# A change to a kernel

A Trainium2 kernel in raw Bass. Each change is traced through the code before it is run; then its result is given, and at the end why.

## The inputs

From the reference program:

~~~python
D_MODEL = 1024
BATCH = 1
SEQ = 512
DEPTH = 2
EPS = 1e-6
DA_HEADS = 8
DA_QK_DIM = 64
DA_V_DIM = 2 * DA_QK_DIM
DA_WIDTH = DA_HEADS * DA_V_DIM
Q_BLOCK = 128
ML_HEADS = 4
ML_QK_DIM = 128
ML_V_DIM = 256
ML_WIDTH = ML_HEADS * ML_V_DIM
ML_CHUNK = 128
CONV_WIDTH = 4
SG_GROUPS = 8
SG_CHUNK = 128
SG_WIDTH = 2 * D_MODEL
SG_GROUP_DIM = SG_WIDTH // SG_GROUPS
EVEN_SIZES = (
    DA_HEADS * 2 * DA_QK_DIM,
    DA_HEADS * 2 * DA_QK_DIM,
    DA_WIDTH,
    DA_WIDTH,
    2 * ML_HEADS * ML_QK_DIM,
    ML_WIDTH,
    ML_HEADS,
    ML_HEADS,
    ML_WIDTH,
    ML_WIDTH,
)
EVEN_IN = sum(EVEN_SIZES)
ODD_SIZES = (SG_WIDTH, SG_WIDTH, SG_WIDTH)
ODD_IN = sum(ODD_SIZES)
DEPTH_2 = 1
N_META = 16
CONV_WIDTH_2 = 3
D_CONV = D_MODEL
CONV_GROUPS = 16
SB_HEAD_DIM = 64
SB_HEADS = 16
D_ATTN = SB_HEADS * SB_HEAD_DIM
N_BRANCH = 2
D_IN = 3 * D_CONV + 3 * D_ATTN + N_BRANCH * D_MODEL
D_FF = 2816
RMS_EPS = 1e-6
_drawn_inputs = setup_inputs
def setup_inputs(seed=0):
    out = dict(first_inputs(seed))
    for name, value in second_inputs(seed + 1).items():
        if name != "x":
            out[name + "_2"] = value
    return out
def setup_inputs(seed=0):
    import zlib
    import numpy as np
    out = dict(_drawn_inputs(seed))
    spreads = {}
    factors = {'l0_b_igate': 64.0,
     'l0_conv_b': 3.16,
     'l0_lambda_q2': 5.565,
     'l0_lambda_k2': 27.493,
     'b_gate_2': 8.0,
     'l0_lambda_q1': 64.0,
     'l0_lambda_k1': 64.0}
    for name, (base, spread) in spreads.items():
        noise = np.random.default_rng([zlib.crc32(name.encode()), seed]).standard_normal(out[name].shape)
        drawn = base * np.exp(spread * noise) if base else spread * noise
        out[name] = __import__('jax').numpy.asarray(drawn.astype(out[name].dtype))
    for name, factor in factors.items():
        out[name] = (out[name] * factor).astype(out[name].dtype)
    return out
~~~

## The kernel

This version passes the check below. Parts that the changes do not touch are left out, as marked.

~~~python
import math
from contextlib import ExitStack
import concourse.bass as bass
from concourse import mybir
ALU = mybir.AluOpType
ACT = mybir.ActivationFunctionType
F32 = mybir.dt.float32
F32R = mybir.dt.float32r
BF16 = mybir.dt.bfloat16
AX_X = mybir.AxisListType.X
P = 128
EPS = 1e-6
# ... lines 13 to 19 left out
def need(eng, sem, n):
    if not (isinstance(n, int) and n <= 0):
        eng.wait_ge(sem, n)
class Chain:
    def __init__(self, eng, sem):
        self.eng, self.sem, self.base, self.n = eng, sem, 0, 0
# ... lines 26 to 29 left out
    def loop(self, it, per):
        self.start, self.per = self.base + self.n, per
        self.base, self.n = self.start + per * it, 0
    def done(self, rounds):
        assert self.n == self.per, (self.n, self.per)
        self.base, self.n = self.start + self.per * rounds, 0
# ... lines 36 to 41 left out
):
    _, T, D = x.shape
    KD = D // P
    NT = T // P
    NM = meta_tokens_2.shape[0]
    TF = NM + T
    MA = 4
    A0 = NM - MA
    TA = TF - A0
    QD = l0_lambda_q1.shape[0]
# ... lines 52 to 54 left out
    KF = w_down_2.shape[1] // P
    HS = D // QD
    KW2 = conv_w_mix_2.shape[1]
    NP = KD
    SG = l1_w_spatial.shape[0]
# ... lines 60 to 88 left out
    for r, rows in enumerate(ROWS):
        at = 0
# ... lines 91 to 95 left out
    with ExitStack() as ctx:
# ... lines 97 to 105 left out
        def sb(reg, name, shape, dt=F32):
            n = 2 if dt == BF16 else 4
            for s in shape[1:]:
                n *= s
            t = nc.alloc_sbuf_tensor_at(name, shape, dt, offset=reg[1])
            reg[1] += (n + 31) // 32 * 32
            assert reg[1] <= reg[2] + 31, (name, reg)
            return t
        def again(reg, skip=0):
            return [reg[0], reg[0] + skip, reg[2]]
        const = region(4960 + 4 * P + 64 + 4 * NM)
        ident = sb(const, "ident", [P, P])
        ones = sb(const, "ones", [P, P])
        ident_b = sb(const, "ident_b", [P, P], BF16)
        mask_le = sb(const, "mask_le", [P, P], BF16)
        mask_lt = sb(const, "mask_lt", [P, P], BF16)
        mask_ge = sb(const, "mask_ge", [P, P], BF16)
        mask_meta = sb(const, "mask_meta", [MA, NM], BF16)
        cols = [sb(const, f"cols{r}", [P, n]) for r, n in enumerate(nrows)]
        half = sb(const, "half", [P, 8])
        ones_r = sb(const, "ones_r", [P, P], F32R)
# ... lines 127 to 132 stand in the diff
        gda = sb(const, "gda", [P, 1])
        gml = sb(const, "gml", [P, 2])
        bif = sb(const, "bif", [HM, 2])
        ms = sb(const, "ms", [P, 8])
        rstd = sb(const, "rstd", [P, 8])
        mx = sb(const, "mx", [P, 2])
# ... lines 139 to 164 left out
        w_ = again(W)
# ... lines 166 to 192 left out
        w_ = again(W)
# ... lines 194 to 196 left out
        vtok = sb(w_, "vtok", [P, 2, NT, P])
        tz = sb(w_, "tz", [P, T])
        zs = sb(w_, "zs", [P, 2, T])
        pr = sb(w_, "pr", [P, 2, T])
# ... lines 201 to 207 left out
        w_ = again(W)
        def turns(*tensors):
            at, ends, made = w_[1], [], []
            for name, shape, *dt in tensors:
                r = [at, at, W[2]]
                made.append(sb(r, name, shape, *dt))
                ends.append(r[1])
            w_[1] = max(ends)
            return made
# ... lines 217 to 236 left out
        w_ = again(W, NORM_BYTES)
# ... lines 238 to 255 left out
        c_hi = sb(X_, "c_hi", [P, KD, TA], F32R)
        c_lo = sb(X_, "c_lo", [P, KD, TA], F32R)
        X_ = again(X)
        m_hi = sb(X_, "m_hi", [P, KD, TA], F32R)
        m_lo = sb(X_, "m_lo", [P, KD, TA], F32R)
        ybufm = sb(again(A), "ybufm", [P, KD, TF])
# ... lines 262 to 285 stand in the diff
        f_c = sb(w_, "f_c", [P, 2, T])
        f_g = sb(w_, "f_g", [P, 2, T])
        f_hi = sb(w_, "f_hi", [P, 2, T], F32R)
        f_lo = sb(w_, "f_lo", [P, 2, T], F32R)
        ob = sb(again(A), "ob", [P, NT, D])
        def bank(name, n=1):
# ... lines 292 to 301 stand in the diff
        hi_done = sem("hi_done")
        lo_done = sem("lo_done")
        tile_done = sem("tile_done")
        act_chain = sem("act_chain")
        dve_chain = sem("dve_chain")
        S = sems("setup", "rows_in first_in meta_in zeros consts ones turned copied lam_step")
        N = sems("norm", "squared taken added summed mean power diag spread copied scaled rounded split residual")
        G = sems("gates", "copied moved_f step")
        DA = sems("diff", "qk v vturned vtok tanh zs scores nmax exp probs turned probsT pv square o sums mean power "
                          "diag spread y yhi ylo")
        ML = sems("mlstm", "conv_in conv silu_t qk v vturned vtok kturned ktok rows spread dmask enm products weights "
                           "update state den num tanh_o h square sums mean power diag spread_r tanh_z zs y yhi "
                           "ylo")
        SV = sems("spatial", "loaded masked turned half gelu sums mean power")
        SU = sems("gating", "gelu tanh z scaled mixed y yhi ylo")
        MX = sems("mix", "half q k v b c x g conv vturned vtok z log w a turned probsT pv o ychi yclo pc "
# ... lines 318 to 320 left out
        META_STEP = {name: i + 1 for i, name in enumerate(
# ... lines 322 to 328 left out
        MIX_COLS = (3 * D, 4 * D, 5 * D, 0, D, 2 * D, 6 * D, 7 * D)
        HALF = [slice(0, TA // 2), slice(TA // 2, TA)]
        FULL = [slice(0, TF // 2), slice(TF // 2, TF)]
        HN, FN = TA // 2, TF // 2
        ROUND_O = ((), (), (), (), (), (0, 1), (2, 3), (4, 5, 6))
        COPIED = (4, 5, 6, 7)
        def added(q):
            return (KD + 1) * q
        DOWN_ORDER = [KD - 2, KD - 1] + list(range(KD - 2))
        def weight_tile(w, c, r0=0):
            return w[r0:r0 + KD * P, bass.ds(c, P)].rearrange("(k p) n -> p k n", p=P)
        def column(name, k=0):
            r, at = col[name]
            return cols[r][:, bass.ds(at + k, 1)]
# ... lines 343 to 393 left out
                             ob[:, :, k * P:(k + 1) * P]).then_inc(out_stored, 16)
            sp.wait_ge(out_stored, 16 * KD)
# ... lines 396 to 402 stand in the diff
                pool.affine_select(out=m[:], in_=m[:], compare_op=ALU.not_equal, fill=1.0, base=0,
                                   pattern=[[-1, P]], channel_multiplier=1)
            pool.affine_select(out=mask_le[:], in_=mask_le[:], compare_op=ALU.is_ge, fill=MASKED, base=0,
                               pattern=[[-1, P]], channel_multiplier=1)
            pool.affine_select(out=mask_lt[:], in_=mask_lt[:], compare_op=ALU.is_ge, fill=MASKED, base=-1,
                               pattern=[[-1, P]], channel_multiplier=1)
# ... lines 409 to 415 stand in the diff
                    pool.dma_start(vrow[a:a + src.shape[0], r, :], src).then_inc(S["rows_in"], 16)
            pool.dma_start(mt[:, :], meta_tokens_2).then_inc(S["meta_in"], 16)
            def power(mean, done, n, meta=0):
                pool.wait_ge(mean, n)
                if meta:
                    pool.tensor_tensor(rstd[0:meta, NT:NT + 1], ms[0:meta, NT:NT + 1], half[0:meta, 0:1], ALU.pow)
                pool.tensor_tensor(rstd[:, 0:NT], ms[:, 0:NT], half[:, 0:NT], ALU.pow).then_inc(done, 1)
            def sum_squares(q, c0):
                pool.memset(acc[:], 0.0).then_inc(N["added"], 1)
                for k in range(KD):
                    pool.wait_ge(N["squared"], KD * q + k + 1)
                    pool.wait_ge(N["added"], added(q) + k + 1)
                    pool.tensor_tensor(acc[:, c0:TF], acc[:, c0:TF], sq[:, k % 2, c0:TF], ALU.add).then_inc(N["added"], 1)
            pool.wait_ge(S["ones"], 1)
# ... lines 430 to 442 left out
            pool.affine_select(out=wsp[:], in_=wsp[:], compare_op=ALU.is_ge, fill=0.0, base=0,
                               pattern=[[0, SG], [-1, P]], channel_multiplier=1).then_inc(SV["masked"], 1)
# ... lines 445 to 450 left out
        def _(act):
            link = Chain(act, act_chain)
            def split(n, it=0, per=0):
# ... lines 454 to 456 left out
                act.activation(w_hi[:, slot], raw[:, slot], ACT.Copy).then_inc(hi_done, 1)
# ... lines 458 to 560 left out
            def ml_head(hd, tail=True):
# ... lines 562 to 586 left out
                for c in range(NT):
                    ch = slice(c * P, (c + 1) * P)
                    ins = act.activation(m_kd[:, 1, c, :], zz[:, 0, ch], ACT.Exp,
                                         bias=acol[:, c, bass.ds(hd, 1)])
# ... lines 591 to 612 left out
            def project(tile0, q, rounds):
                with act.Fori(0, rounds) as i:
                    for f in range(2):
# ... lines 616 to 620 left out
                        act.activation(ybuf[:, bass.ds(i * 2 + f, 1), NM:TF], pj[:, f:f + 1, :],
                                       ACT.Copy).then_inc(N["taken"], 1)
# ... lines 623 to 639 left out
            def round_y(f):
                act.wait_ge(SU["y"], f + 1)
                act.activation(s_hi[:, bass.ds(f, 1), :], yb[:].unsqueeze(1), ACT.Copy).then_inc(SU["yhi"], 1)
            def uz(f, i, c, prev=True):
# ... lines 644 to 650 left out
                act.activation(zt[:], pj[:, (U_0 + c + 1) % 2, :], ACT.Tanh, scale=0.5).then_inc(SU["tanh"], 1)
# ... lines 652 to 656 left out
            round_y(2 * KD - 1)
            project(R_0, 3, KD // 2)
# ... lines 659 to 689 stand in the diff
                    ins, done = act.activation(cb[:, HALF[hf]], pj[:, hf, 0:HN], ACT.Copy), "b"
                elif t == 4:
                    ins, done = act.activation(cc[:, HALF[hf]], pj[:, hf, 0:HN], ACT.Copy), "c"
                else:
                    g = t - 6
                    ins = act.activation(gates[:, g, bass.ds(p, 1), HALF[hf]], pj[:, hf:hf + 1, 0:HN], ACT.Tanh,
                                         scale=0.5, bias=hbg[:, bass.ds(p + g * KD, 1)])
                    done = "g"
                ins.then_inc(MX[done], 1)
            def round_o(k):
                act.wait_ge(MX["yclo"], KD)
                act.wait_ge(MX["meta_step"], META_STEP["out"])
                act.wait_ge(MX["o"], k + 1)
# ... lines 703 to 711 stand in the diff
                            act.wait_ge(MX["half"], p * 8 + (t + 1))
# ... lines 713 to 720 stand in the diff
                    if kind == "in" and t != 5:
                        finished(P_0 + t, p, 8)
                        take(t, p, par, 1, not prev2)
                    if kind == "conv":
                        for k in ROUND_O[t]:
# ... lines 726 to 741 stand in the diff
            finished(P_0 + 8 * NP - 1)
            for k in range(KD):
# ... lines 744 to 751 stand in the diff
                act.wait_ge(MX["pa"], 3 * f + 3)
                if f == 0:
                    finished(C_0 + KD - 1)
                act.activation(m_hi[:, f, :], gates[:, 1, f, :], ACT.Copy).then_inc(MX["mhi"], 1)
            for f in range(KD):
                split(W_0 + f + AHEAD)
                for hf in range(2):
                    if hf == 0:
                        act.wait_ge(MX["half"], 8 * NP + 2 * KD + f + 1)
# ... lines 761 to 767 left out
                    ins.then_inc(N["squared"] if hf else MX["meta"], 1)
# ... lines 769 to 772 left out
            def up(f, i, c, first=False):
# ... lines 774 to 777 left out
                for hf in range(2):
# ... lines 779 to 782 left out
                    act.activation(f_u[:, par, HALF[hf]], pj[:, hf, 0:HN], ACT.Copy).then_inc(FF["u"], 1)
# ... lines 784 to 791 left out
            def round_f(k, c):
# ... lines 793 to 795 left out
                act.activation(f_hi[:, c % 2, :], yf[:, bass.ds(k, 1), :].rearrange("p a t -> p (a t)"),
                               ACT.Copy).then_inc(FF["yhi"], 1)
# ... lines 798 to 820 left out
        def _(pe):
# ... lines 822 to 904 left out
            def scores(hd, qt, par):
# ... lines 906 to 911 left out
                for c in range(2):
                    r = slice(c * QD, (c + 1) * QD)
                    ins = pe.matmul(zz[:, c, 0:n], qT[r, par, qt * P:n], kT[r, par, 0:n], start=False, stop=True,
                                    skip_group_check=True)
# ... lines 916 to 994 left out
            def ml_head(hd, tail=True):
# ... lines 996 to 1019 left out
                for c in range(NT):
                    ins = pe.matmul(zz[:, 0, c * P:(c + 1) * P], ident_b[:], mask_ge[:], start=False, stop=(c == NT - 1),
                                    skip_group_check=True)
# ... lines 1023 to 1093 left out
            def v_first():
# ... lines 1095 to 1097 left out
                for k in range(KD):
                    pe.wait_ge(N["split"], KD + k + 1)
                    for t in range(NT):
                        dst = pj[:, t // 2, (t % 2) * 2 * P:(t % 2 + 1) * 2 * P]
# ... lines 1102 to 1104 left out
                        pe.matmul(dst, x_lo[:, k, tok], w_hi[:, slot:slot + 2, k, :], start=False, stop=False,
                                  skip_group_check=True)
# ... lines 1107 to 1111 left out
            def v_unit(c, i):
# ... lines 1113 to 1115 left out
                for t in range(NT):
                    dst = pj[:, t // 2, (t % 2) * 2 * P:(t % 2 + 1) * 2 * P]
# ... lines 1118 to 1165 left out
            def halves(n, it, per, half_done, hi, lo, at, width, free, ready=None, middle=None):
# ... lines 1167 to 1175 left out
                for hf in range(2):
# ... lines 1177 to 1179 left out
                    tok = slice(at + hf * width, at + (hf + 1) * width)
                    dst = pj[:, hf, 0:width]
                    for k in range(KD):
                        pe.matmul(dst, w_hi[:, slot, k, :], hi[:, k, tok], start=(k == 0), stop=False)
# ... lines 1184 to 1219 stand in the diff
                        if kind == "conv":
                            if t:
                                pe.wait_ge(MX["pc"], 2 * t - 1 + hf)
                            else:
                                pe.wait_ge(MX["g"], 4 * NP - 1 + hf)
# ... lines 1225 to 1227 left out
                        elif t == 7:
                            pe.wait_ge(MX["g"], p * 4 + (hf + 1))
                        else:
                            pe.wait_ge(MX["qkvbcx"[t - 1]], p * 2 + (hf + 1))
# ... lines 1232 to 1242 stand in the diff
                        at, width = (0, FN) if t in (1, 2) else (A0, HN)
                        halves(P_0 + t, p, 8, MX["half"], x_hi, x_lo, at, width, free, ready=ready,
                               middle=turn_v if t == 3 else None)
                    else:
# ... lines 1247 to 1264 stand in the diff
                    pe.wait_ge(MX["vtok"], NP)
                    pe.matmul(aux[0:MA, 0, 0:HS * NM], ident_b[0:MA, 0:MA],
                              mask_meta[:].unsqueeze(1).to_broadcast([MA, HS, NM]), start=True, stop=True)
                    for odd in range(2):
                        if odd:
                            ins.then_inc(MX["meta_step"], 1)
                            pe.wait_ge(MX["meta_step"], META_STEP["even"])
                        for hh, p, r in heads[odd::2]:
                            ins = pe.matmul(aux[0:MA, 0, hh * NM:(hh + 1) * NM], s_qm[r, p, :], s_km[r, p, :],
                                            start=False, stop=(hh == HS - 1), skip_group_check=True)
# ... lines 1275 to 1288 stand in the diff
            pair(1, 1, prev2=False)
            with pe.Fori(0, NP // 2 - 1) as i:
# ... lines 1291 to 1302 stand in the diff
                    if f:
                        pe.wait_ge(MX["pa"], 3 * f - 2 + hf)
# ... lines 1305 to 1308 left out
            for f in range(KD):
                def free(hf):
                    if f == 0:
                        pe.wait_ge(MX["pa"], 3 * KD - 2 + hf)
                    elif hf == 0:
                        pe.wait_ge(MX["meta"], f)
# ... lines 1315 to 1340 left out
            def down(n, i, c):
# ... lines 1342 to 1344 left out
                first, last = isinstance(n, int) and n == 0, isinstance(n, int) and n == KF - 1
# ... lines 1346 to 1371 left out
        def _(dve):
# ... lines 1373 to 1515 left out
            def copy_turned(hd, qt):
                j = hd * NT + qt
                dve.wait_ge(DA["turned"], j + 1)
                need(dve, DA["pv"], j)
                dve.tensor_copy(paT[:, 0:qt + 1, :].rearrange("p a b -> p (a b)"),
                                tt[:, 0, 0:(qt + 1) * P]).then_inc(DA["probsT"], 1)
# ... lines 1522 to 1560 left out
                        dve.tensor_copy(vtok[:, par].rearrange("p a b -> p (a b)"), aux[:, 0, :]).then_inc(DA["vtok"], 1)
# ... lines 1562 to 1715 left out
            dve.tensor_scalar(ms[:, 0:NT], vsum[:], 1.0 / (2 * D), EPS, ALU.mult, ALU.add).then_inc(SV["mean"], 1)
# ... lines 1717 to 1722 left out
            def rest_y(f):
                dve.wait_ge(SU["yhi"], f + 1)
                dve.tensor_tensor(s_lo[:, bass.ds(f, 1), :], yb[:].unsqueeze(1), s_hi[:, bass.ds(f, 1), :].bitcast(F32),
                                  ALU.subtract).then_inc(SU["ylo"], 1)
            def uz(f, i, c, prev=True):
# ... lines 1728 to 1730 left out
                dve.tensor_tensor(gvs[:, c // 2], gv[:, bass.ds(f, 1), :, :].rearrange("p a t n -> p (a t) n"),
                                  rstd[:, 0:NT].unsqueeze(2).to_broadcast([P, NT, P]), ALU.mult).then_inc(SU["scaled"], 1)
# ... lines 1733 to 1754 left out
            mean_squares(4, NM)
            scale_x(4, 2, "pre2", 0, TF)
# ... lines 1757 to 1779 stand in the diff
                                         ALU.add, ALU.mult).then_inc(done, 1)
            def meta_queries(t):
                if t == 1:
                    dve.wait_ge(MX["meta_step"], META_STEP["logs"])
                    mz = aux[0:MA, 0, 0:HS * NM]
# ... lines 1785 to 1811 stand in the diff
                        split(C_0 + t + AHEAD)
                        for hf in range(2):
                            if hf == 0:
                                dve.wait_ge(MX["half"], 8 * NP + t + 1)
# ... lines 1816 to 1821 stand in the diff
                        continue
                    split(P_0 + t + AHEAD, p, 8)
                    if t == 2:
                        dve.wait_ge(MX["q"], p * 2 + 1)
                        dve.wait_ge(MX["k"], p * 2 + 1)
                        dve.tensor_copy(s_qm[:, bass.ds(p, 1), :], s_q[:, par:par + 1, 0:MA])
                        dve.tensor_copy(s_km[:, bass.ds(p, 1), :], s_k[:, par:par + 1, 0:NM])
# ... lines 1829 to 1837 stand in the diff
                            dve.wait_ge(MX["c"], p * 2 + (hf + 1))
                            if hf == 0:
                                dve.wait_ge(MX["half"], p * 8 + 6)
                            else:
# ... lines 1842 to 1847 stand in the diff
                                               ALU.mult))
                        for j in range(KW2 - 1):
                            link(dve.scalar_tensor_tensor(cv[:], cx[:, j:j + TA], column("cw2", p + j * KD), cv[:],
                                                          ALU.mult, ALU.add))
# ... lines 1852 to 1854 left out
            def rest_o(k):
                dve.wait_ge(MX["ahi"], k + 1)
                dve.tensor_tensor(a_lo[:, k, :], oT[:, k, :], a_hi[:, k, :].bitcast(F32),
                                  ALU.subtract).then_inc(MX["alo"], 1)
            def rest_conv(k):
                dve.wait_ge(MX["ychi"], k + 1)
                dve.tensor_tensor(c_lo[:, k, :], yc[:, k, :], c_hi[:, k, :].bitcast(F32),
                                  ALU.subtract).then_inc(MX["yclo"], 1)
# ... lines 1863 to 1878 stand in the diff
                dve.wait_ge(MX["mhi"], f + 1)
                dve.tensor_tensor(m_lo[:, f, :], gates[:, 1, f, :], m_hi[:, f, :].bitcast(F32),
                                  ALU.subtract).then_inc(MX["mlo"], 1)
            for f in range(KD):
                split(A_0 + f + AHEAD)
                for hf in range(2):
                    if hf == 0:
                        dve.wait_ge(MX["half"], 8 * NP + KD + f + 1)
# ... lines 1887 to 1892 left out
                dve.tensor_tensor(gates[:, 1, f, :], gates[:, 1, f, :], gates[:, 0, f, :], ALU.add).then_inc(MX["pa"], 1)
# ... lines 1894 to 1978 left out
~~~

## The check

Each version is built for the chip and then run in the instruction-level simulator with its race detector on. The run must end, and the outputs must be finite and agree with the reference within bounds. A version can fail by a data race, a semaphore race, a deadlock, NaN or inf, wrong values, a read of memory that it has not written, or a refusal by the build. The simulator fills memory that was never written with NaN and refuses most reads of bytes that still belong to an earlier tile. The race detector takes semaphore waits and drains, with what follows from them, as order. Queue order serves between TensorE's matmuls and transposes, except in the row-tile case below; on another engine it does not order a compute instruction's write after an earlier compute instruction's read, whatever the distance. It also counts as data races, when nothing orders them, two engines on one PSUM bank and 32-partition quadrant, reads included; two matmuls from different row tiles of one tiling mode into one bank and quadrant; and two Pool instructions in which different Q7 cores both read or both write the same 16 partitions, the cores being counted from each operand's start partition. A wait on an engine's compute instruction covers its earlier compute instructions. Most reads of SBUF or PSUM bytes last written under another tensor's name are refused, padding included.

## Change 1, to the kernel above

~~~diff
--- before.py
+++ after.py
@@ -127,6 +127,7 @@
         rs_hi = sb(const, "rs_hi", [P, NT], F32R)
         rs_lo = sb(const, "rs_lo", [P, NT], F32R)
         dgm = sb(const, "dgm", [NM, NM])
+        own_head = sb(const, "own_head", [2 * NM, P])
         lamd = sb(const, "lamd", [1, 2])
         lame = sb(const, "lame", [P, 2])
         lam = sb(const, "lam", [P, 1])
@@ -262,24 +263,23 @@
         w_ = again(W)
         s_q = sb(w_, "s_q", [P, 2, TA])
         s_k = sb(w_, "s_k", [P, 2, TF])
-        s_v = sb(w_, "s_v", [P, TF])
+        s_v = sb(w_, "s_v", [P, NM + TF])
         s_vt = sb(w_, "s_vt", [P, 2, NT, P])
-        s_vm = sb(w_, "s_vm", [NM, NP, P])
+        s_vm = sb(w_, "s_vm", [2 * NM, NP, P])
+        s_vmp = sb(w_, "s_vmp", [2 * NM, 2, P])
         s_qm = sb(w_, "s_qm", [P, NP, MA])
         s_km = sb(w_, "s_km", [P, NP, NM])
         cb = sb(w_, "cb", [P, TA])
-        cc = sb(w_, "cc", [P, TA])
+        cc, cv = turns(("cc", [P, TA]), ("cv", [P, TA]))
         cx = sb(w_, "cx", [P, TA + KW2 - 1])
-        cv = sb(w_, "cv", [P, TA])
-        s_e = sb(w_, "s_e", [P, TF])
-        s_c = sb(w_, "s_c", [P, TF])
-        s_a = sb(w_, "s_a", [P, TF])
-        s_aT = sb(w_, "s_aT", [P, NT, P])
-        s_aTm = sb(w_, "s_aTm", [NM, P])
-        s_vmp = sb(w_, "s_vmp", [NM, 2, P])
+        s_e = sb(w_, "s_e", [P, 2, TF])
+        s_a = sb(w_, "s_a", [P, 2, T])
+        s_zm = sb(w_, "s_zm", [P, 2, NM])
+        s_am = sb(w_, "s_am", [P, 2, NM])
+        s_aT = sb(w_, "s_aT", [P, 2, NT, P])
+        s_aTm = sb(w_, "s_aTm", [2 * NM, P])
         s_me = sb(w_, "s_me", [MA, HS * NM])
-        s_mc = sb(w_, "s_mc", [MA, HS * NM])
-        s_mT = sb(w_, "s_mT", [NM, HS * MA])
+        s_mT = sb(w_, "s_mT", [2 * NM, NP * MA])
         yf = sb([A[0], A[0], B[2]], "yf", [P, KF, T])
         w_ = again(W, NORM_BYTES)
         f_u = sb(w_, "f_u", [P, 2, TA])
@@ -292,10 +292,10 @@
             return ctx.enter_context(nc.psum_tensor(name, [P, n, 512], F32))
         pj = bank("pj", 2)
         zz = bank("zz", 2)
-        tt = bank("tt")
+        tr = bank("tr", 2)
+        tt, rb = tr[:, 0:1, :], tr[:, 1:2, :]
         oo = bank("oo")
         aux = bank("aux")
-        rb = bank("rb")
         banks = [pj[:, 0, :], pj[:, 1, :], zz[:, 0, :], zz[:, 1, :], tt[:, 0, :], oo[:, 0, :], aux[:, 0, :], rb[:, 0, :]]
         x_in = [sem(f"x_in{t}") for t in range(NT)]
         raw_in = [sem(f"raw_in{s}") for s in range(NSLOT)]
@@ -396,7 +396,8 @@
         @block.gpsimd
         def _(pool):
             for m in (ident, ident_b, mask_le, mask_lt, mask_ge, mask_meta):
-                zeros = pool.memset(m[:], 0.0)
+                pool.memset(m[:], 0.0)
+            zeros = pool.memset(own_head[:], 1.0)
             zeros.then_inc(S["zeros"], 1)
             pool.wait_ge(S["zeros"], 1)
             for m in (ident, ident_b):
@@ -409,7 +410,11 @@
             pool.affine_select(out=mask_ge[:], in_=mask_ge[:], compare_op=ALU.is_ge, fill=MASKED, base=0,
                                pattern=[[1, P]], channel_multiplier=-1)
             pool.affine_select(out=mask_meta[:], in_=mask_meta[:], compare_op=ALU.is_ge, fill=MASKED, base=A0 - 1,
-                               pattern=[[-1, NM]], channel_multiplier=1).then_inc(S["consts"], 1)
+                               pattern=[[-1, NM]], channel_multiplier=1)
+            pool.affine_select(out=own_head[:, 0:QD], in_=own_head[:, 0:QD], compare_op=ALU.is_ge, fill=0.0, base=NM - 1,
+                               pattern=[[0, QD]], channel_multiplier=-1)
+            pool.affine_select(out=own_head[:, QD:P], in_=own_head[:, QD:P], compare_op=ALU.is_ge, fill=0.0, base=-NM,
+                               pattern=[[0, QD]], channel_multiplier=1).then_inc(S["consts"], 1)
             for r in (1, 2):
                 for name, src in ROWS[r]:
                     a = col[name][1]
@@ -659,31 +664,38 @@
             squares(4, 0, TF, lambda k: (N["residual"], KD + k + 1))
             spread(4, NM)
             round_x(2, 0, TF)
-            def logs(pr, e):
-                n = NM + (e % NT + 1) * P
-                z = zz[:].rearrange("p b n -> p (b n)")[:, 512 - NM:512 - NM + n]
-                if e in (6, 7):
+            def logs(pr, d):
+                n, j = (d + 1) * P, pr * NT + d
+                if d in (0, NT - 1):
                     act.preload_act_table_set("natural_log_exp_and_others")
-                act.wait_ge(MX["z"], pr * 8 + (e + 1))
-                link(act.activation(s_e[:, 0:n], z, ACT.Abs))
-                link(act.activation(s_e[:, 0:n], s_e[:, 0:n], ACT.Exp, scale=-1.0))
-                act.activation(s_e[:, 0:n], s_e[:, 0:n], ACT.Ln, bias=1.0).then_inc(MX["log"], 1)
-            def weights(pr, e):
-                n, j = NM + (e % NT + 1) * P, pr * 8 + e
+                act.wait_ge(MX["z"], j + 1)
+                need(act, MX["a"], j)
+                if d < NT - 1:
+                    link(act.activation(s_e[:, :, 0:NM + n], zz[:, :, 0:NM + n], ACT.Abs))
+                else:
+                    act.activation(s_e[:, :, NM:NM + n], zz[:, :, 0:n], ACT.Abs)
+                    link(act.activation(s_e[:, :, 0:NM], s_zm[:], ACT.Abs))
+                link(act.activation(s_e[:, :, 0:NM + n], s_e[:, :, 0:NM + n], ACT.Exp, scale=-1.0))
+                act.activation(s_e[:, :, 0:NM + n], s_e[:, :, 0:NM + n], ACT.Ln, bias=1.0).then_inc(MX["log"], 1)
+            def weights(pr, d):
+                n, j = (d + 1) * P, pr * NT + d
                 act.wait_ge(MX["w"], j + 1)
                 need(act, MX["turned"], j)
-                act.activation(s_a[:, 0:n], s_c[:, 0:n], ACT.Exp).then_inc(MX["a"], 1)
+                act.activation(s_am[:], s_e[:, :, 0:NM], ACT.Exp)
+                act.activation(s_a[:, :, 0:n], s_e[:, :, NM:NM + n], ACT.Exp).then_inc(MX["a"], 1)
             def take(t, p, par, hf, first):
                 if t == 0:
                     if not first and hf == 0:
-                        act.wait_ge(MX["z"], (p - 1) * 8)
+                        act.wait_ge(MX["z"], (p - 1) * NT)
                     ins, done = act.activation(s_q[:, par, HALF[hf]], pj[:, hf, 0:HN], ACT.Copy, scale=QD ** -0.5), "q"
                 elif t == 1:
                     ins, done = act.activation(s_k[:, par, FULL[hf]], pj[:, hf, 0:FN], ACT.Copy), "k"
                 elif t == 2:
                     if hf == 0:
                         need(act, MX["vturned"], p)
-                    ins, done = act.activation(s_v[:, FULL[hf]], pj[:, hf, 0:FN], ACT.Copy), "v"
+                        act.activation(s_v[:, 0:NM], pj[:, 0, 0:NM], ACT.Copy)
+                    at = slice(NM + hf * FN, NM + (hf + 1) * FN)
+                    ins, done = act.activation(s_v[:, at], pj[:, hf, 0:FN], ACT.Copy), "v"
                 elif t == 3:
                     if hf == 0:
                         need(act, MX["conv"], p)
@@ -703,9 +715,8 @@
                 act.activation(a_hi[:, k, :], oT[:, k, :], ACT.Copy).then_inc(MX["ahi"], 1)
             def pair(p, par, kind="in", prev=True, prev2=True):
                 for t in range(8):
-                    item = (p - 1, t - 1) if t and prev else (p - 2, 7) if prev2 and not t else None
-                    if item:
-                        logs(*item)
+                    if t % 2 and prev:
+                        logs(p - 1, t // 2)
                     if kind == "in":
                         split(P_0 + t + AHEAD, p, 8)
                         if t < 5:
@@ -713,8 +724,10 @@
                             take(t, p, par, 0, not prev2)
                     if kind == "conv":
                         split(C_0 + t + AHEAD)
-                    if item:
-                        weights(*item)
+                    if t == 0 and prev2:
+                        weights(p - 2, NT - 1)
+                    if t and t % 2 == 0 and prev:
+                        weights(p - 1, t // 2 - 1)
                     if kind == "in" and t > 5:
                         act.wait_ge(MX["half"], p * 8 + (t + 1))
                         take(t, p, par, 0, not prev2)
@@ -726,16 +739,17 @@
                             round_o(k)
                     if kind == "conv" and t == 1:
                         act.wait_ge(MX["meta_step"], META_STEP["scores"])
+                        act.wait_ge(MX["probsT"], (NP - 1) * NT)
                         mz = aux[0:MA, 0, 0:HS * NM]
                         link(act.activation(s_me[:], mz, ACT.Abs))
                         link(act.activation(s_me[:], s_me[:], ACT.Exp, scale=-1.0))
                         act.activation(s_me[:], s_me[:], ACT.Ln, bias=1.0).then_inc(MX["meta_step"], 1)
                         act.wait_ge(MX["meta_step"], META_STEP["weights"])
-                        act.activation(s_mc[:], s_mc[:], ACT.Exp).then_inc(MX["meta_step"], 1)
+                        act.activation(s_me[:], s_me[:], ACT.Exp).then_inc(MX["meta_step"], 1)
             pair(0, 0, prev=False, prev2=False)
             pair(1, 1, prev2=False)
             with act.Fori(0, NP // 2 - 1) as i:
-                link.loop(i, 2 * 8 * 2)
+                link.loop(i, 2 * NT * 2)
                 pair(i * 2 + 2, 0)
                 pair(i * 2 + 3, 1)
             link.done(NP // 2 - 1)
@@ -744,8 +758,7 @@
                 act.wait_ge(MX["conv"], NP)
                 act.activation(c_hi[:, k, :], yc[:, k, :], ACT.Copy).then_inc(MX["ychi"], 1)
             pair(NP, 0, "conv")
-            logs(NP - 1, 7)
-            weights(NP - 1, 7)
+            weights(NP - 1, NT - 1)
             round_o(KD - 1)
             for f in range(KD):
                 split(A_0 + f + AHEAD)
@@ -1184,36 +1197,47 @@
                         pe.matmul(dst, w_hi[:, slot, k, :], lo[:, k, tok], start=False, stop=False)
                         ins = pe.matmul(dst, w_lo[:, slot, k, :], hi[:, k, tok], start=False, stop=(k == KD - 1))
                     ins.then_inc(tile_done if hf else half_done, 1)
-            def item_scores(pr, e, par):
-                c, qt = e // NT, e % NT
-                r, q0 = slice(c * QD, (c + 1) * QD), MA + qt * P
-                if e == 0:
+            def pair_scores(pr, d, par):
+                q0, n = MA + d * P, (d + 1) * P
+                last = d == NT - 1
+                meta = 0 if last else NM
+                rows = [slice(c * QD, (c + 1) * QD) for c in range(2)]
+                if d == 0:
                     pe.wait_ge(MX["q"], pr * 2 + 2)
                     pe.wait_ge(MX["k"], pr * 2 + 2)
-                need(pe, MX["w"], pr * 8 + e)
-                pe.matmul(zz[:, 0, 512 - NM:512], s_q[r, par, q0:q0 + P], s_k[r, par, 0:NM], start=True, stop=True)
-                pe.matmul(zz[:, 1, qt * P:(qt + 1) * P], ident_b[:], mask_lt[:], start=True, stop=True)
-                pe.matmul(zz[:, 1, 0:(qt + 1) * P], s_q[r, par, q0:q0 + P], s_k[r, par, NM:NM + (qt + 1) * P],
-                          start=False, stop=True, skip_group_check=True).then_inc(MX["z"], 1)
-            def turn_item(pr, e):
-                j, qt = pr * 8 + e, e % NT
+                need(pe, MX["w"], pr * NT + d)
+                for c in range(2):
+                    pe.matmul(zz[:, c, meta + d * P:meta + n], ident_b[:], mask_lt[:], start=True, stop=True)
+                for c, r in enumerate(rows):
+                    ins = pe.matmul(zz[:, c, 0:meta + n], s_q[r, par, q0:q0 + P], s_k[r, par, NM - meta:NM + n],
+                                    start=False, stop=True, skip_group_check=True)
+                if d == NT - 2:
+                    for c, r in enumerate(rows):
+                        ins = pe.matmul(zz[:, c, NM + n:2 * NM + n], s_q[r, par, q0 + P:q0 + 2 * P], s_k[r, par, 0:NM],
+                                        start=False, stop=True, skip_group_check=True)
+                ins.then_inc(MX["z"], 1)
+            def turn_pair(pr, d):
+                j = pr * NT + d
                 pe.wait_ge(MX["a"], j + 1)
                 need(pe, MX["probsT"], j)
-                pe.transpose(rb[0:NM, 0, 0:P], s_a[:, 0:NM], ident[:])
-                for k in range(qt + 1):
-                    ins = pe.transpose(tt[:, 0, k * P:(k + 1) * P], s_a[:, NM + k * P:NM + (k + 1) * P], ident[:])
+                pe.transpose(aux[0:2 * NM, 0, 512 - P:512], s_am[:].rearrange("p c n -> p (c n)"), ident[:])
+                for c in range(2):
+                    for k in range(d + 1):
+                        ins = pe.transpose(tr[:, c, k * P:(k + 1) * P], s_a[:, c, k * P:(k + 1) * P], ident[:])
                 ins.then_inc(MX["turned"], 1)
-            def item_values(pr, e, par):
-                j, c, qt = pr * 8 + e, e // NT, e % NT
-                r = slice(c * QD, (c + 1) * QD)
-                dst = oo[r, 0, qt * P:(qt + 1) * P]
+            def pair_values(pr, d, par):
+                j, at = pr * NT + d, slice(d * P, (d + 1) * P)
                 pe.wait_ge(MX["probsT"], j + 1)
-                if e == 0:
+                if d == 0:
                     pe.wait_ge(MX["vtok"], pr + 1)
                     need(pe, MX["o"], pr)
-                for k in range(qt + 1):
-                    pe.matmul(dst, s_vt[:, par, k, r], s_aT[:, k, :], start=(k == 0), stop=False)
-                pe.matmul(dst, s_vmp[:, par, r], s_aTm[:], start=False, stop=True).then_inc(MX["pv"], 1)
+                for k in range(d + 1):
+                    for c in range(2):
+                        r = slice(c * QD, (c + 1) * QD)
+                        pe.matmul(oo[r, 0, at], s_vt[:, par, k, r], s_aT[:, c, k, :], start=(k == 0), stop=False,
+                                  skip_group_check=True)
+                pe.matmul(oo[:, 0, at], s_vmp[:, par, :], s_aTm[:], start=False, stop=True,
+                          skip_group_check=True).then_inc(MX["pv"], 1)
             def pair(p, par, kind="in", prev=True, prev2=True, first=False):
                 for t in range(8):
                     def free(hf):
@@ -1232,11 +1256,11 @@
                     def turn_v():
                         pe.wait_ge(MX["v"], p * 2 + 2)
                         if prev:
-                            pe.wait_ge(MX["probsT"], p * 8 - 6)
-                        pe.transpose(rb[0:NM, 0, 0:P], s_v[:, 0:NM], ident[:])
+                            pe.wait_ge(MX["probsT"], p * NT - 3)
+                        pe.transpose(rb[0:2 * NM, 0, 0:P], s_v[:, 0:2 * NM], ident[:])
                         for k in range(NT):
-                            ins = pe.transpose(aux[:, 0, k * P:(k + 1) * P], s_v[:, NM + k * P:NM + (k + 1) * P],
-                                               ident[:])
+                            ins = pe.transpose(aux[:, 0, k * P:(k + 1) * P],
+                                               s_v[:, 2 * NM + k * P:2 * NM + (k + 1) * P], ident[:])
                         ins.then_inc(MX["vturned"], 1)
                     if kind == "in":
                         ready = (lambda k: pe.wait_ge(N["split"], 2 * KD + k + 1)) if first and t == 0 else None
@@ -1247,18 +1271,20 @@
                         ready = (lambda k: pe.wait_ge(MX["yclo"], k + 1)) if t == 0 else None
                         halves(C_0 + t, 0, 0, MX["half"], c_hi, c_lo, 0, HN, free, ready=ready)
                         meta_queries(t)
-                    if prev:
-                        item_scores(p - 1, t, 1 - par)
-                    if t < 2 and prev2:
-                        item_values(p - 2, t + 6, par)
-                    if t >= 2 and prev:
-                        item_values(p - 1, t - 2, 1 - par)
-                    if t == 0 and prev2:
-                        turn_item(p - 2, 7)
-                    if t > 0 and prev:
-                        if t == 3 and kind == "in":
-                            pe.wait_ge(MX["vtok"], p + 1)
-                        turn_item(p - 1, t - 1)
+                    if t % 2 == 0:
+                        if prev:
+                            pair_scores(p - 1, t // 2, 1 - par)
+                        if t == 0 and prev2:
+                            turn_pair(p - 2, NT - 1)
+                        if t and prev:
+                            if t == 4:
+                                pe.wait_ge(*((MX["vtok"], p + 1) if kind == "in" else (MX["meta_step"], META_STEP["out"])))
+                            turn_pair(p - 1, t // 2 - 1)
+                    else:
+                        if t == 1 and prev2:
+                            pair_values(p - 2, NT - 1, par)
+                        if t > 1 and prev:
+                            pair_values(p - 1, t // 2 - 1, 1 - par)
             def meta_queries(t):
                 heads = [(hh, hh // 2, slice(hh % 2 * QD, (hh % 2 + 1) * QD)) for hh in range(HS)]
                 if t == 0:
@@ -1275,14 +1301,14 @@
                     ins.then_inc(MX["meta_step"], 1)
                 if t == 2:
                     pe.wait_ge(MX["meta_step"], META_STEP["probs"])
-                    for hh, p, r in heads:
-                        ins = pe.transpose(aux[0:NM, 0, hh * MA:(hh + 1) * MA], s_mc[:, hh * NM:(hh + 1) * NM],
+                    for p in range(NP):
+                        ins = pe.transpose(aux[0:2 * NM, 0, p * MA:(p + 1) * MA], s_me[:, p * 2 * NM:(p + 1) * 2 * NM],
                                            ident[0:MA, 0:MA])
                     ins.then_inc(MX["meta_step"], 1)
                 if t == 3:
                     pe.wait_ge(MX["meta_step"], META_STEP["probsT"])
-                    for hh, p, r in heads:
-                        ins = pe.matmul(aux[r, 0, p * MA:(p + 1) * MA], s_vm[:, p, r], s_mT[:, hh * MA:(hh + 1) * MA],
+                    for p in range(NP):
+                        ins = pe.matmul(aux[:, 0, p * MA:(p + 1) * MA], s_vm[:, p, :], s_mT[:, p * MA:(p + 1) * MA],
                                         start=True, stop=True)
                     ins.then_inc(MX["meta_step"], 1)
             pair(0, 0, prev=False, prev2=False, first=True)
@@ -1291,12 +1317,11 @@
                 pair(i * 2 + 2, 0)
                 pair(i * 2 + 3, 1)
             pair(NP, 0, "conv")
-            item_values(NP - 1, 6, 1)
             def last_item(k):
-                if k == KD // 2:
-                    turn_item(NP - 1, 7)
+                if k == 1:
+                    turn_pair(NP - 1, NT - 1)
                 if k == KD - 1:
-                    item_values(NP - 1, 7, 1)
+                    pair_values(NP - 1, NT - 1, 1)
                 pe.wait_ge(MX["alo"], k + 1)
             for f in range(KD):
                 def free(hf):
@@ -1757,23 +1782,35 @@
             link(dve.memset(cx[:, 0:KW2 - 1], 0.0))
             def finished(n, it=0, per=0):
                 dve.wait_ge(tile_done, n + per * it + NSLOT + 1)
-            def weights(pr, e):
-                n, j = NM + (e % NT + 1) * P, pr * 8 + e
-                z = zz[:].rearrange("p b n -> p (b n)")[:, 512 - NM:512 - NM + n]
+            def weights(pr, d):
+                n, j = (d + 1) * P, pr * NT + d
+                m = NM + n
                 dve.wait_ge(MX["log"], j + 1)
-                link(dve.scalar_tensor_tensor(s_e[:, 0:n], z, 0.0, s_e[:, 0:n], ALU.max, ALU.add))
-                back = s_e[:, 0:n][:, ::-1]
-                link(dve.tensor_tensor_scan(s_c[:, 0:n][:, ::-1], back, back, 0.0, ALU.add, ALU.max))
-                dve.tensor_tensor(s_c[:, 0:n], z, s_c[:, 0:n], ALU.subtract).then_inc(MX["w"], 1)
-            def copy_turned(pr, e):
-                j, qt = pr * 8 + e, e % NT
+                if d == NT - 2:
+                    dve.tensor_copy(s_zm[:], zz[:, :, m:m + NM])
+                if d < NT - 1:
+                    parts = [(s_e[:, :, 0:m], zz[:, :, 0:m])]
+                else:
+                    parts = [(s_e[:, :, NM:m], zz[:, :, 0:n]), (s_e[:, :, 0:NM], s_zm[:])]
+                for e, z in parts:
+                    ins = dve.scalar_tensor_tensor(e, z, 0.0, e, ALU.max, ALU.add)
+                link(ins)
+                for c in range(2):
+                    back = s_e[:, c, 0:m][:, ::-1]
+                    ins = dve.tensor_tensor_scan(back, back, back, 0.0, ALU.add, ALU.max)
+                link(ins)
+                for e, z in parts:
+                    ins = dve.tensor_tensor(e, z, e, ALU.subtract)
+                ins.then_inc(MX["w"], 1)
+            def copy_turned(pr, d):
+                j = pr * NT + d
                 dve.wait_ge(MX["turned"], j + 1)
                 need(dve, MX["pv"], j)
-                dve.tensor_copy(s_aTm[:], rb[0:NM, 0, 0:P])
-                dve.tensor_copy(s_aT[:, 0:qt + 1, :].rearrange("p a b -> p (a b)"),
-                                tt[:, 0, 0:(qt + 1) * P]).then_inc(MX["probsT"], 1)
+                dve.tensor_copy(s_aTm[:], aux[0:2 * NM, 0, 512 - P:512])
+                dve.tensor_copy(s_aT[:, :, 0:d + 1, :].rearrange("p c a b -> p c (a b)"),
+                                tr[:, :, 0:(d + 1) * P]).then_inc(MX["probsT"], 1)
             def copy_o(pr):
-                dve.wait_ge(MX["pv"], pr * 8 + 8)
+                dve.wait_ge(MX["pv"], pr * NT + NT)
                 dve.tensor_copy(oT[:, bass.ds(pr, 1), MA:TA], oo[:, 0:1, :]).then_inc(MX["o"], 1)
             def gated(g, f, hf, done):
                 dve.scalar_tensor_tensor(gates[:, g, f, HALF[hf]], gates[:, g, f, HALF[hf]], 1.0, pj[:, hf, 0:HN],
@@ -1785,27 +1822,22 @@
                     link(dve.scalar_tensor_tensor(s_me[:], mz, 0.0, s_me[:], ALU.max, ALU.add))
                     for hh in range(HS):
                         back = s_me[:, hh * NM:(hh + 1) * NM][:, ::-1]
-                        ins = dve.tensor_tensor_scan(s_mc[:, hh * NM:(hh + 1) * NM][:, ::-1], back, back, 0.0, ALU.add,
-                                                     ALU.max)
+                        ins = dve.tensor_tensor_scan(back, back, back, 0.0, ALU.add, ALU.max)
                     link(ins)
-                    dve.tensor_tensor(s_mc[:], mz, s_mc[:], ALU.subtract).then_inc(MX["meta_step"], 1)
+                    dve.tensor_tensor(s_me[:], mz, s_me[:], ALU.subtract).then_inc(MX["meta_step"], 1)
                 if t == 3:
                     dve.wait_ge(MX["meta_step"], META_STEP["turned"])
-                    dve.tensor_copy(s_mT[:], aux[0:NM, 0, 0:HS * MA]).then_inc(MX["meta_step"], 1)
+                    dve.tensor_copy(s_mT[:], aux[0:2 * NM, 0, 0:NP * MA]).then_inc(MX["meta_step"], 1)
                 if t == 4:
                     dve.wait_ge(MX["meta_step"], META_STEP["values"])
                     dve.tensor_copy(oT[:, :, 0:MA], aux[:, 0, 0:NP * MA].rearrange("p (a b) -> p a b",
                                                                                  a=NP)).then_inc(MX["meta_step"], 1)
             def pair(p, par, kind="in", prev=True, prev2=True):
                 for t in range(8):
-                    if t < 2 and prev2:
-                        copy_turned(p - 2, t + 6)
-                    if t >= 2 and prev:
-                        copy_turned(p - 1, t - 2)
-                    if t == 0 and prev2:
-                        weights(p - 2, 7)
-                    if t > 0 and prev:
-                        weights(p - 1, t - 1)
+                    if t == 1 and prev2:
+                        copy_turned(p - 2, NT - 1)
+                    if t > 1 and t % 2 and prev:
+                        copy_turned(p - 1, t // 2 - 1)
                     if t == 2 and prev2:
                         copy_o(p - 2)
                     if kind == "conv":
@@ -1816,6 +1848,8 @@
                             else:
                                 finished(C_0 + t)
                             gated(0, t, hf, MX["pc"])
+                            if hf == 0 and t % 2:
+                                weights(p - 1, t // 2)
                         meta_queries(t)
                         for k in ROUND_O[t]:
                             rest_o(k)
@@ -1829,9 +1863,10 @@
                     if t == 3:
                         dve.wait_ge(MX["vturned"], p + 1)
                         if prev2:
-                            dve.wait_ge(MX["pv"], p * 8 - 8)
-                        dve.tensor_copy(s_vm[:, bass.ds(p, 1), :], rb[0:NM, 0:1, 0:P])
-                        dve.tensor_copy(s_vmp[:, par, :], rb[0:NM, 0, 0:P])
+                            dve.wait_ge(MX["pv"], (p - 1) * NT)
+                        dve.tensor_tensor(s_vmp[:, par, :], rb[0:2 * NM, 0, 0:P], own_head[:], ALU.mult)
+                        dve.tensor_tensor(s_vm[:, bass.ds(p, 1), :], rb[0:2 * NM, 0:1, 0:P], own_head[:].unsqueeze(1),
+                                          ALU.mult)
                         dve.tensor_copy(s_vt[:, par].rearrange("p a b -> p (a b)"), aux[:, 0, :]).then_inc(MX["vtok"], 1)
                     if t == 5:
                         for hf in range(2):
@@ -1842,6 +1877,10 @@
                                 finished(P_0 + 5, p, 8)
                             dve.tensor_tensor(cx[:, KW2 - 1 + hf * HN:KW2 - 1 + (hf + 1) * HN], cc[:, HALF[hf]],
                                               pj[:, hf, 0:HN], ALU.mult).then_inc(MX["x"], 1)
+                            if prev and hf == 0:
+                                weights(p - 1, t // 2)
+                    elif t % 2 and prev:
+                        weights(p - 1, t // 2)
                     if t == 6:
                         dve.wait_ge(MX["x"], p * 2 + 2)
                         link(dve.tensor_scalar(cv[:], cx[:, KW2 - 1:KW2 - 1 + TA], column("cw2", p + (KW2 - 1) * KD), None,
@@ -1863,16 +1902,14 @@
             pair(0, 0, prev=False, prev2=False)
             pair(1, 1, prev2=False)
             with dve.Fori(0, NP // 2 - 1) as i:
-                link.loop(i, 2 * (8 * 2 + KW2))
+                link.loop(i, 2 * (NT * 2 + KW2))
                 pair(i * 2 + 2, 0)
                 pair(i * 2 + 3, 1)
             link.done(NP // 2 - 1)
             for k in range(KD):
                 rest_conv(k)
             pair(NP, 0, "conv")
-            copy_turned(NP - 1, 6)
-            weights(NP - 1, 7)
-            copy_turned(NP - 1, 7)
+            copy_turned(NP - 1, NT - 1)
             copy_o(NP - 1)
             rest_o(KD - 1)
             def rest_merged(f):
~~~

### Trace

1. The hunks in order.
- Const: adds `own_head` [32,128], 512 bytes.
- W tensors: `s_v`, `s_vm`, `s_vmp` and `s_aTm` widen. `cc`/`cv` share bytes. `s_e`, `s_a` and `s_aT` hold two heads. `s_zm`/`s_am` are new; `s_c`/`s_mc` go.
- PSUM: `tt`/`rb` become slices of a two-bank `tr`.
- Pool: memset and two selects of `own_head`.
- ACT: `logs`/`weights` per pair and d=0..3; a double meta copy into `s_v`; a meta wait on `probsT`; chain count `2 * NT * 2`.
- PE: `pair_scores`, `turn_pair` (`aux` columns 384:512 and both `tr` banks), `pair_values`, meta matmuls with K=32, `last_item`.
- DVE: `weights`, `copy_turned`, masked `s_vm`/`s_vmp`, in-place scans, new order.

2. Space in W. NM=16, TA=516, TF=528. Bytes: s_q 4128, s_k 4224, s_v 2176, s_vt 4096, s_vm 4096, s_vmp 1024, s_qm 128, s_km 512, cb 2080, cc/cv 2080, cx 2080, s_e 4224, s_a 4096, s_zm 128, s_am 128, s_aT 4096, s_aTm 512, s_me 1024, s_mT 128. The sum is 40960, which is 1120 above before. The size of W is left out. The round total looks like a deliberate fit, but that is not proof.

3. Space in const. The region is 4960+512+64+64 = 5600. The printed tensors except `cols` and `own_head` take 3040. Three `cols` of at most 128 columns take at most 1536, and `own_head` 512, making 5088. Further const tensors may stand in lines left out, so about 512 bytes of worst-case room remain. No overflow is shown.

4. PSUM banks: pj 2, zz 2, tr 2, oo 1, aux 1 = 8. `tt[:, 0, ...]` and `rb[0:32, 0, ...]` index valid slices.

5. `own_head`. The memset precedes the `zeros` increment, and the selects follow `pool.wait_ge(S["zeros"], 1)`. Columns 0:64 keep p<=15 and columns 64:128 keep p>=16. `consts` now sits on the last select, so it covers both. Both start at partition 0 and touch disjoint columns. DVE first reads it after `vturned`, behind PE transposes that need `ident` from the same setup.

6. `cc`/`cv` aliasing. ACT writes `cc` at t=4, after its t=3 `need(act, MX["conv"], p)`, so the previous `cv` is consumed. DVE writes `cv` at t=6 after `MX["x"] >= 2p+2`, so its own reads of `cc` are done. Each column of each name (516 columns) is rewritten before it is read.

7. `pair_scores` bits. For d=0..2 the mask with start=True goes to 16+128d..16+n in bank c. The score matmul over 0:16+n finds clear bits elsewhere and overwrites, and adds under the mask. At d=2 columns 400:416 take the meta scores of query tile 3 (388:516 of `s_q`), again on clear bits. At d=3 the scores fill 0:512. Each zz bank sees only one 64-row tile, so no two row tiles meet in a bank.

8. Does `s_zm` survive and arrive in time? DVE copies zz 400:416 at d=2 before w becomes 4pr+3. PE's d=3 waits `need(pe, MX["w"], pr * NT + d)` for that value, and ACT's d=3 waits z. The next overwrite comes a pair later, behind `log`. Ordered.

9. `s_e` and zz. ACT `logs` waits z>=j+1 and a>=j, so its own earlier exp has read `s_e`. DVE waits log, PE waits w. ACT and DVE therefore never read zz together. The two unlinked instructions at d=3 are covered by the link on the later one. The scans are in place over identical reversed patterns. The inputs are nonnegative, so add then max gives the running sum. PSUM is only one input of each DVE instruction.

10. Chain counts. ACT: 4 calls × 2 links × 2 pairs = 16 = `2 * NT * 2`. DVE: 4×2 plus 3 for the convolution, twice, = 22 = `2 * (NT * 2 + KW2)`. Weights at t=5 occur once, under hf==0, and the `elif` excludes a second call.

11. `aux` and `rb` in an ordinary pair. PE t=2 does `turn_pair(p-1,0)`. `turn_v` at t=3 waits `probsT` 4p-3, exactly that item's copy, which DVE issues first at t=3. `turn_pair(p-1,1)` at t=4 waits `vtok` p+1. In pair 1, `turn_pair(0,0)` waits a>=1, which follows w>=1 from DVE after pair 0's `vtok` copies. No reader shares a bank with a writer.

12. `aux` in the conv pair. `meta_queries(0)` follows `pair_values(6,2)`, which waited `probsT` 27. `turn_pair(6,3)` then writes columns 384:512; it clears bits, but the meta sums in 0:256 are complete. ACT reads `mz` after `probsT` >= 28, so it does not meet DVE's copy in the bank. At t=2 PE waits `probs` before transposing. Could `turn_pair(7,0)` collide with DVE's read of the turned meta weights? DVE's t=3 `copy_turned(7,0)` waits turned>=29 first, and the `s_mT` copy comes after. PE's meta values then wait the meta `probsT` step, and t=4 waits `out` before writing `aux` again. Closed.

13. Values. At d=0, c=0 starts quadrants 0-1 and c=1 starts quadrants 2-3. Per the Trainium skill's PSUM page, `first_mm` clears only the bank × written quadrants, so neither wipes the other. The last K=32, M=128 matmul adds where all bits are set. Clearing bits for older columns leaves their data. `o` guards reuse: `copy_o(p-2)` at t=2, first new write at t=3.

14. Meta values. `s_v[:, 0:32]` holds the meta tokens twice; after transposing and `own_head`, rows 0:16 serve head 0 and 16:32 head 1. `s_am` and `s_me` put the heads in that same order. Text starts at 32 and ends at 544 = NM+TF. `s_vmp` reuse waits pv >= 4(p-1), which is all of pair p-2.

15. Is there a cycle? In a middle pair: PE t0 scores, ACT t1 logs, DVE t1 weights, ACT t2 exp, PE t2 turn, DVE t3 copy, PE t3 values. For d=2: PE t4, ACT t5, DVE t5 inside hf 0, ACT t6, PE t6. PE's t=6 second half needs DVE's later `x`, held by log from ACT t5, which needs PE t4. For d=3: PE t6, ACT and DVE t7, ACT next t0, PE t0. No edge points back.

16. Tail. `last_item(1)` turns (7,3) after ACT's closing `weights`. DVE copies (7,3), k=7 issues the values, pv reaches 32, then `copy_o(7)`, `round_o(7)`, `rest_o(7)` release alo 8. PE issues the values before that wait, so it ends.

17. Weighing. No printed line leads to a fault. The riskiest new access is the shared `aux` bank during the conv pair, closed by `act.wait_ge(MX["probsT"], (NP - 1) * NT)` and the t=4 wait on `out`. What remains is the unseen sizes of const and W. The forecast is a pass.

Verdict before the run: it passes the check (chance of passing: 83 in 100).

### Result

The version passed the check. It also gave the right result on a Trainium2 chip.

## Why change 1 passed

A near version failed with a data race:

~~~text
PsumBankConflict: PSUM bank conflict (core 0): Activation READ(tr) and the earlier PE WRITE(tr) both use PSUM bank 4, partitions 0-31, and nothing orders them: the earlier instruction is PE instruction #5374 and engine Activation is only synchronized with PE instructions through #5370.
Prior Instruction I-6575 :  PE Matmult out=[dt.float32@tr_set+256:[[1024, 128], [1, 128]]] in=[dt.float32@ident_49_set:[[128, 128], [1, 128]], dt.float32@s_a_189_set+256:[[1024, 128], [1, 128]]] start_tensor_calc=True stop_tensor_calc=True is_transpose=True tile_size=(128, 128) tile_position=(0, 0) 
[cut]
~~~

From that version to this one (the hunks that bear on the fault; 2 others are left out):

~~~diff
--- before.py
+++ after.py
@@ -275,4 +275,5 @@
         s_e = sb(w_, "s_e", [P, 2, TF])
         s_a = sb(w_, "s_a", [P, 2, T])
+        s_zm = sb(w_, "s_zm", [P, 2, NM])
         s_am = sb(w_, "s_am", [P, 2, NM])
         s_aT = sb(w_, "s_aT", [P, 2, NT, P])
@@ -331,5 +332,4 @@
         HN, FN = TA // 2, TF // 2
         ROUND_O = ((), (), (), (), (), (0, 1), (2, 3), (4, 5, 6))
-        META_AT = 512 - 2 * NM
         COPIED = (4, 5, 6, 7)
         def added(q):
@@ -675,5 +675,5 @@
                 else:
                     act.activation(s_e[:, :, NM:NM + n], zz[:, :, 0:n], ACT.Abs)
-                    link(act.activation(s_e[:, :, 0:NM], tr[:, :, META_AT:META_AT + NM], ACT.Abs))
+                    link(act.activation(s_e[:, :, 0:NM], s_zm[:], ACT.Abs))
                 link(act.activation(s_e[:, :, 0:NM + n], s_e[:, :, 0:NM + n], ACT.Exp, scale=-1.0))
                 act.activation(s_e[:, :, 0:NM + n], s_e[:, :, 0:NM + n], ACT.Ln, bias=1.0).then_inc(MX["log"], 1)
@@ -1211,8 +1212,8 @@
                     ins = pe.matmul(zz[:, c, 0:meta + n], s_q[r, par, q0:q0 + P], s_k[r, par, NM - meta:NM + n],
                                     start=False, stop=True, skip_group_check=True)
-                if last:
+                if d == NT - 2:
                     for c, r in enumerate(rows):
-                        ins = pe.matmul(tr[:, c, META_AT:META_AT + NM], s_q[r, par, q0:q0 + P], s_k[r, par, 0:NM],
-                                        start=True, stop=True)
+                        ins = pe.matmul(zz[:, c, NM + n:2 * NM + n], s_q[r, par, q0 + P:q0 + 2 * P], s_k[r, par, 0:NM],
+                                        start=False, stop=True, skip_group_check=True)
                 ins.then_inc(MX["z"], 1)
             def turn_pair(pr, d):
@@ -1786,8 +1787,10 @@
                 m = NM + n
                 dve.wait_ge(MX["log"], j + 1)
+                if d == NT - 2:
+                    dve.tensor_copy(s_zm[:], zz[:, :, m:m + NM])
                 if d < NT - 1:
                     parts = [(s_e[:, :, 0:m], zz[:, :, 0:m])]
                 else:
-                    parts = [(s_e[:, :, NM:m], zz[:, :, 0:n]), (s_e[:, :, 0:NM], tr[:, :, META_AT:META_AT + NM])]
+                    parts = [(s_e[:, :, NM:m], zz[:, :, 0:n]), (s_e[:, :, 0:NM], s_zm[:])]
                 for e, z in parts:
                     ins = dve.scalar_tensor_tensor(e, z, 0.0, e, ALU.max, ALU.add)
~~~

The easiest place to break is the meta score of query tile 3. At d=3 the text scores fill all 512 columns of each `zz` bank, so those 16 columns need another home.

The near version wrote them to `tr[:, :, META_AT:META_AT + NM]`. On PE, `pair_scores(p - 1, 3)` at t=6 raises `z`, and `turn_pair(p - 1, 2)` follows at once into the same banks. ACT, released by `z`, reads `tr` meanwhile. The message fits: ACT is ordered through #5370. Then come the `s_am` transpose and k=0, 1, 2 of c=0. The last of these four is #5374: its offset 256 is k=2. That #5370 is the increment is likely; the message does not say so.

The passing version computes these scores at d=2 into `zz` columns 400:416. `dve.tensor_copy(s_zm[:], zz[:, :, m:m + NM])` saves them before w reaches 4pr+3, the value d=3 scores wait for. ACT reads `s_zm` after d=3's `z`, so it is ordered behind the copy, and in the printed lines of this phase `tr` has only DVE as reader.

The message reports two engines on one PSUM bank and quadrant with no order between them. The columns were disjoint: the write shown goes to 256:384, and ACT read 480:496. The PSUM page of the Trainium skill measures the same collision on trn2.

The trace in hindsight. The forecast was right. Step 8 decided it: the copy precedes w = 4pr+3, and ACT's d=3 read follows through `z`. Step 9 closes the `zz` readers.

Recounted: W 40960 and 39840 bytes, difference 1120; printed const 3040, with the assumed parts 5088 of 5600; chain counts 16 and 22; `probsT` 27 and 28; `turned` 29; columns 400:416 and 388:516. 

Steps 2 and 3 rest on left-out sizes. Step 2 adds a guess about a deliberate fit; the pass settles both doubts. Step 17 names `aux` in the conv pair as riskiest. That is a real risk, but the printed run failed in `tr`.

To carry over. When scores are moved to spare columns of a PSUM bank, list what the writing engine issues into that bank right after the increment that releases the reader. Disjoint columns do not help; look for a wait, or a copy to SBUF made before the bank is reused.
